# A change to a kernel

A Trainium2 kernel in raw Bass for eight cores. Each change is traced through the code before it is run; then its result is given, and at the end why.

## The inputs

From the reference program:

~~~python
D_MODEL = 1024
BATCH = 1
SEQ = 1024
DEPTH = 2
DEC_BATCH = 8
DEC_SEQ = 4
PAST_LEN = 4096
PAGE_SIZE = 128
D_CONV_A = D_MODEL // 2
D_CONV_B = D_MODEL // 2
CONV_A_WIDTH = 31
CONV_B_WIDTH = 3
N_HEADS = 8
Q_LORA = 384
KV_LORA = 256
QK_NOPE = 128
QK_ROPE = 64
V_DIM = 128
ROPE_THETA = 10000.0
SM_SCALE = (QK_NOPE + QK_ROPE) ** -0.5
Q_BLOCK = 128
D_FF = -(-8 * D_MODEL // (3 * 256)) * 256
N_CONV_LAYERS = (DEPTH + 1) // 2
N_MLA_LAYERS = DEPTH // 2
RMS_EPS = 1e-6
LN_EPS = 1e-5
kernel_name = "hybrid_conformer_shortconv_mla_decoder_step"
~~~

The reference program's inputs, by name, type and shape, before any split over the cores:

~~~text
x_prompt: float32 [1, 1024, 1024]
x_sample: float32 [8, 4, 1024]
state_conv_a: float32 [1, 8, 30, 512]
state_conv_b: float32 [1, 8, 2, 512]
cache_kv_latent: float32 [1, 320, 128, 256]
cache_k_rope: float32 [1, 320, 128, 64]
page_table: int32 [8, 32]
mix_pre_gain: float32 [2, 1024]
mix_post_gain: float32 [2, 1024]
ffn_pre_gain: float32 [2, 1024]
ffn_post_gain: float32 [2, 1024]
w_ffn_gate: float32 [2, 1024, 2816]
w_ffn_up: float32 [2, 1024, 2816]
w_ffn_down: float32 [2, 2816, 1024]
w_in_conv: float32 [1, 1024, 2560]
conv_a_w: float32 [1, 31, 512]
conv_a_b: float32 [1, 512]
ln_a_gain: float32 [1, 512]
ln_a_bias: float32 [1, 512]
conv_b_w: float32 [1, 3, 512]
w_out_conv: float32 [1, 1024, 1024]
w_in_mla: float32 [1, 1024, 704]
q_norm_gain: float32 [1, 384]
w_uq: float32 [1, 384, 1536]
kv_norm_gain: float32 [1, 256]
w_uk: float32 [1, 256, 8, 128]
w_uv: float32 [1, 256, 8, 128]
w_o_mla: float32 [1, 1024, 1024]
~~~

## The kernel

This version passes the check below. Parts that the changes do not touch are left out, as marked.

~~~python
from contextlib import ExitStack
import numpy as np
import concourse.bass as bass
from concourse import mybir
F32 = mybir.dt.float32
F32R = mybir.dt.float32r
I32 = mybir.dt.int32
U32 = mybir.dt.uint32
ALU = mybir.AluOpType
ACT = mybir.ActivationFunctionType
AX_X = mybir.AxisListType.X
CORES = 8
STATE_STORES, LATENT_STORES, OUT_STORES = 4, 4, 2
P = 128
SEQ = 1024
DEC_BATCH, DEC_SEQ = 1, 4
SAMPLE = DEC_BATCH * DEC_SEQ
TOKENS = SEQ + SAMPLE
OWN = SEQ // CORES
OWN_TOKENS = OWN + SAMPLE
OWN_FIRST = CORES - 1
GROUPS = 3
GW = 344
ALL_GROUPS = [slice(g * GW, min((g + 1) * GW, TOKENS)) for g in range(GROUPS)]
# ... lines 25 to 29 left out
CC = CHAN // P
TAPS_A, TAPS_B = 31, 3
PAD_A, PAD_B = TAPS_A - 1, TAPS_B - 1
# ... lines 33 to 35 left out
QT = SEQ // P
# ... lines 37 to 43 left out
ROW_CONV_B = 64
# ... lines 45 to 49 left out
PARAM_ROWS = ROW_KVN + LC
TAP_ROWS = TAPS_A * CC
# ... lines 52 to 62 left out
class Norm:
    POOL_SHARE = 3
    def __init__(self, nc, ctx, c, tag, units, space=None, total=None, ready=None, folds=0):
# ... lines 66 to 68 left out
        squares, self.rstd = space or [ctx.enter_context(nc.sbuf_tensor(f"norm_{n}_{tag}", [P, size], F32))[:]
                                       for n, size in (("squares", 2 * half), ("rstd", c.gw))]
        self.squares = [squares[:, j * half:(j + 1) * half].rearrange("p (k n) -> p k n", n=c.gw) for j in range(2)]
        self.total = total or ctx.enter_context(nc.psum_tensor(f"total_{tag}", [P, c.gw], F32))
# ... lines 73 to 117 left out
    def fold(self, dve, u):
        n = self.c.widths[self.units[u][0]]
        (first, rest), chunks = self.squares, self.units[u][3]
        for i in range(self.folds):
# ... lines 122 to 127 left out
            dve.tensor_tensor(first[:, 0:chunks, 0:n], first[:, 0:chunks, 0:n], rest[:, 0:chunks, 0:n], ALU.add).then_inc(self.folded, 1)
    def sum(self, pe, u):
# ... lines 130 to 138 left out
        for k, x in enumerate(chunks):
            mm = pe.matmul(self.total[:, 0:n], self.c.ones[:], x, start=(k == 0), stop=(k == len(chunks) - 1))
        mm.then_inc(self.summed, 1)
    def root(self, act, u, *free):
# ... lines 143 to 146 left out
        act.activation(self.rstd[:, 0:n], self.total[:, 0:n], ACT.Sqrt, bias=self.c.eps[:, 0:1],
# ... lines 148 to 153 left out
    def scale(self, dve, u, between=lambda: None):
# ... lines 155 to 160 left out
        if col is None:
            at, rstd = c.groups[g], self.rstd[:, 0:n].unsqueeze(1).to_broadcast([P, chunks, n])
            dve.tensor_tensor(dst[:, 0:chunks, at], src[:, 0:chunks, at], rstd, ALU.mult).then_inc(self.scaled, 1)
            return
        for k in range(chunks):
            ins = dve.scalar_tensor_tensor(out=dst[:, k, c.groups[g]], in0=src[:, k, c.groups[g]], scalar=c.param[:, col + k:col + k + 1],
                                           in1=self.rstd[:, 0:n], op0=ALU.mult, op1=ALU.mult)
# ... lines 168 to 176 left out
    def share(self, eng, u, part):
# ... lines 178 to 181 left out
        if kind == "post":
            eng.wait_ge(self.scaled, u + 1)
            eng.tensor_tensor(c.y[:, a:b, at], c.y[:, a:b, at], dst[:, a:b, at], ALU.add).then_inc((self.residual_pool, self.residual_dve)[part], 1)
# ... lines 185 to 204 left out
class Stream:
# ... lines 206 to 219 left out
    def fold(self, pool, n):
        if self.gains(n) is not None:
# ... lines 222 to 224 left out
            pool.tensor_tensor(self.c.raw[r][:], self.c.raw[r][:], gain, ALU.mult).then_inc(self.folded, 1)
# ... lines 226 to 266 left out
def load_stage(nc, c, t):
    XRING, LEAD, DIAGONALS = 5, 2, 4
    with ExitStack() as ctx:
# ... lines 270 to 274 left out
        SQUARES = 4
# ... lines 276 to 330 left out
        def _(act):
            def square(i):
                if i == QT:
                    act.wait_ge(tail_landed, 16)
                    out, src, total = squares[i % SQUARES][0:SAMPLE], tail_rows[:], square_sum[0:SAMPLE, QT:QT + 1]
                else:
                    act.wait_ge(landed[i % XRING], 16 * (i // XRING + 1))
                    out, src, total = squares[i % SQUARES], rows[:, i % XRING, :], square_sum[:, i:i + 1]
                if i >= SQUARES:
                    act.wait_ge(squared, i - SQUARES + 1)
                act.activation(out, src, ACT.Square, accum_out=total).then_inc(squared, 1)
# ... lines 342 to 348 left out
            def high(i):
                if i == QT:
                    act.wait_ge(small_turned, 1)
                    act.copy(c.hi[:, :, SEQ:TOKENS], sample_columns(NORMED_SAMPLE)).then_inc(hi_set, 1)
# ... lines 353 to 369 left out
        def _(pool):
# ... lines 371 to 374 left out
            for i in range(QT):
# ... lines 376 to 378 left out
                pool.tensor_tensor(gained[i % 2], rows[:, i % XRING, :], gain, ALU.mult).then_inc(gained_set, 1)
# ... lines 380 to 382 left out
            pool.tensor_tensor(gained_tail, tail_rows[:], gain[0:SAMPLE], ALU.mult).then_inc(gained_set, 1)
        @block.vector
        def _(dve):
            def invert(i):
# ... lines 387 to 391 left out
                    dve.wait_ge(normed, 2 * (i - DIAGONALS) + 2)
                dve.tensor_scalar(out[:], c.ident[0:p, 0:p], rstd[0:p, i:i + 1], None, ALU.mult).then_inc(diagonal_set, 1)
            def keep(i):
                dve.wait_ge(turned, 2 * i + 1)
                dve.tensor_copy(c.y[:, 0:4, i * P:(i + 1) * P], plain_bank[0][:].rearrange("p (k n) -> p k n", k=4)).then_inc(kept[0], 1)
            def low(i):
                for half in range(2):
                    at = c.hi[:, 4 * half:4 * half + 4, i * P:(i + 1) * P]
                    dve.wait_ge(hi_set, 2 * i + half + 1)
                    dve.tensor_tensor(c.lo[:, 4 * half:4 * half + 4, i * P:(i + 1) * P],
                                      normed_bank[2 * (i % 2) + half][:].rearrange("p (k n) -> p k n", k=4), at.bitcast(F32),
                                      ALU.subtract).then_inc(lo_set, 1)
            dve.wait_ge(ident_landed, 16)
            for i in range(-LEAD, QT):
                if i + LEAD <= QT:
                    invert(i + LEAD)
                if i >= 0:
                    keep(i)
                    low(i)
            dve.wait_ge(small_turned, 1)
            dve.tensor_copy(c.param[:], param_bank[:, 0:PARAM_ROWS + TAP_ROWS]).then_inc(small_kept, 1)
            dve.wait_ge(hi_set, 2 * QT + 1)
            dve.tensor_copy(c.y[:, :, SEQ:TOKENS], sample_columns(0)).then_inc(small_kept, 1)
            dve.tensor_copy(c.state[:], small_bank[:, STATES:STATES + CC * ST].rearrange("p (k n) -> p k n", k=CC)).then_inc(small_kept, 1)
            dve.tensor_tensor(c.lo[:, :, SEQ:TOKENS], sample_columns(NORMED_SAMPLE), c.hi[:, :, SEQ:TOKENS].bitcast(F32),
                              ALU.subtract).then_inc(lo_set, 1)
        @block.tensor
        def _(pe):
            def turn(i):
                pe.wait_ge(landed[i % XRING], 16 * (i // XRING + 1))
                for half in range(2):
                    if i:
                        pe.wait_ge(kept[half], i)
                    for k in range(4):
                        mm = pe.transpose(plain_bank[half][:, k * P:(k + 1) * P], rows[:, i % XRING, (4 * half + k) * P:(4 * half + k + 1) * P], c.ident[:])
                    mm.then_inc(turned, 1)
            def turn_scaled(i):
                pe.wait_ge(diagonal_set, i + 1)
                pe.wait_ge(gained_set, i + 1)
                for half in range(2):
                    if i >= 2:
                        pe.wait_ge(lo_set, 2 * (i - 2) + half + 1)
                    for k in range(4):
                        mm = pe.matmul(normed_bank[2 * (i % 2) + half][:, k * P:(k + 1) * P], gained[i % 2][:, (4 * half + k) * P:(4 * half + k + 1) * P],
                                       diagonal[i % DIAGONALS][:], start=True, stop=True)
                    mm.then_inc(normed, 1)
            pe.wait_ge(ident_landed, 16)
            turn(0)
            turn_scaled(0)
            for i in range(1, QT):
                turn(i)
                turn_scaled(i)
            pe.wait_ge(small_landed, 16 * 13)
            pe.transpose(param_bank[:, 0:PARAM_ROWS], param_rows[:], c.ident[0:PARAM_ROWS, 0:PARAM_ROWS])
            pe.transpose(param_bank[:, PARAM_ROWS:PARAM_ROWS + TAP_ROWS], tap_rows[:], c.ident[0:TAP_ROWS, 0:TAP_ROWS])
            for k in range(CC):
                at = STATES + k * ST
                pe.transpose(small_bank[:, at:at + PAD_A], state_a[:, k * P:(k + 1) * P], c.ident[0:PAD_A, 0:PAD_A])
                pe.transpose(small_bank[:, at + PAD_A:at + ST], state_b[:, k * P:(k + 1) * P], c.ident[0:PAD_B, 0:PAD_B])
            for k in range(DC):
                pe.transpose(small_bank[:, k * SAMPLE:(k + 1) * SAMPLE], tail_rows[:, k * P:(k + 1) * P], c.ident[0:SAMPLE, 0:SAMPLE])
            pe.wait_ge(diagonal_set, QT + 1)
            pe.wait_ge(gained_set, QT + 1)
            for k in range(DC):
                at = NORMED_SAMPLE + k * SAMPLE
                mm = pe.matmul(small_bank[:, at:at + SAMPLE], gained_tail[:, k * P:(k + 1) * P], tail_diagonal[:], start=True, stop=True)
            mm.then_inc(small_turned, 1)
def conv_stage(nc, c, t):
    mix = c.acc
    with ExitStack() as ctx:
        sb = lambda n, s, d=F32: ctx.enter_context(nc.sbuf_tensor(n, s, d))
        sem = lambda n: nc.alloc_semaphore(n)
        ps = lambda n, s: ctx.enter_context(nc.psum_tensor(n, s, F32))
        gates = sb("gates", [P, 4, TOKENS])
        sig, val = [gates[:, j, :] for j in (0, 1)], [gates[:, j, :] for j in (2, 3)]
        cg, bi, bg = (gates[:, j, :] for j in range(3))
        apad = sb("a_prompt", [P, CC, PAD_A + SEQ])
        apad_s, zpad_s = sb("a_sample", [P, CC, PAD_A + DEC_SEQ]), sb("z_sample", [P, CC, PAD_B + DEC_SEQ])
        zpad = [sb("z_prompt", [P, PAD_B + SEQ])[:], gates[:, 3, 0:PAD_B + SEQ]]
        flat = apad[:].rearrange("p k n -> p (k n)")
# ... lines 472 to 479 stand in the diff
        pads_set, tails_kept, chunk_added = sem("pads_set"), sem("tails_kept"), sem("chunk_added")
        early_set, early_added, sample_multiplied, sample_summed = (sem(n) for n in ("early_tap_set", "early_tap_added", "sample_taps_set", "sample_taps_summed"))
        early_hi, silu_done = sem("first_mix_hi"), sem("ln_silu_done")
        SHARES = ((0, Norm.POOL_SHARE), (Norm.POOL_SHARE, DC))
        def early_low(eng, part):
            a, b = SHARES[part]
            eng.wait_ge(early_hi, part + 1)
            eng.tensor_tensor(c.lo[:, a:b, c.groups[0]], mix[:, a:b, c.groups[0]], c.hi[:, a:b, c.groups[0]].bitcast(F32), ALU.subtract)
        summed, mean_set, centred, squared, summed2, root_set, rstd_set, scaled = (sem(f"ln_{n}") for n in (
            "summed", "mean_set", "centred", "squared", "summed_squares", "root_set", "rstd_set", "scaled"))
        stream = Stream(nc, c, "conv", conv_and_out_views(t), lambda n: n % RAW if n < CONV_BLOCKS else OUT_SLOT[n - CONV_BLOCKS], first=RAW)
        block = ctx.enter_context(nc.Block())
        AHEAD = CONV_BLOCKS + 2
        place = {what: n for n, what in enumerate(CONV_SEQ)}
        LN_SUMS, LN_SQUARES = place[C_GATE, CC - 1], place[B_IN, CC - 1]
        chunk_sum = mix[:, DC - 1, :]
        sample_taps = chunk_sum[:, 0:CC * DEC_SEQ * TAPS_A].rearrange("p (k s w) -> p k s w", k=CC, s=DEC_SEQ)
        PER_BLOCK = 3
        EARLY_TAPS, EARLY_FROM = (0, 6, 9, 12), (0, 3, 5, 8)
        early = {}
        for i in range(CC):
            for w in range(EARLY_TAPS[i]):
                early.setdefault(EARLY_FROM[i] + w // PER_BLOCK, []).append((i, w))
        early_order = sum((early[n] for n in sorted(early)), [])
        early_scratch = [mix[:, CC + 1 + j, 0:SEQ] for j in range(2)]
        CUT = EARLY_TAPS[CC - 1] + (TAPS_A - EARLY_TAPS[CC - 1]) // 2
        def early_adds(i, w):
            return sum(v > 0 for _, v in early_order[:early_order.index((i, w))])
        def taps_by_dve(i, w=TAPS_A):
            return sum(TAPS_A - EARLY_TAPS[x] for x in range(i)) + w - EARLY_TAPS[i]
        def wait_taken(eng, what):
            eng.wait_ge(taken, GROUPS * (place[what] + 1))
        @block.sync
        def _(sp):
            for n in range(RAW, AHEAD):
                stream.load(sp, n)
        @block.tensor
        def _(pe):
            def sum_squares(pe, g):
                pe.wait_ge(squared, g + 1)
                for k in range(CC):
                    mm = pe.matmul(sum_bank[g][:, 0:c.widths[g]], c.ones[:], squares[g % 2][:, k, 0:c.widths[g]], start=(k == 0), stop=(k == CC - 1))
                mm.then_inc(summed2, 1)
            for n in range(CONV_BLOCKS):
                if n == LN_SUMS:
                    for g in range(GROUPS):
                        pe.wait_ge(chunk_added, CC - 1)
                        if g:
                            pe.wait_ge(mean_set, g)
                        pe.matmul(total[:, 0:c.widths[g]], c.ones[:], chunk_sum[:, c.groups[g]], start=True, stop=True).then_inc(summed, 1)
                stream.wait(pe, n)
                for g in range(GROUPS):
                    if n >= 2:
                        pe.wait_ge(taken, GROUPS * (n - 2) + g + 1)
                    stream.product(pe, bank[n % 2][g][:, 0:c.widths[g]], n, c, g).then_inc(done, 1)
                    if (n, g) == (LN_SUMS, 1):
                        sum_squares(pe, 0)
                        pe.wait_ge(mean_set, GROUPS)
                        sum_squares(pe, 1)
                    if (n, g) == (LN_SQUARES, 0):
                        pe.wait_ge(root_set, 1)
                        sum_squares(pe, 2)
        @block.scalar
        def _(act):
            def take(n):
                s, i = CONV_SEQ[n]
                if s in (A_GATE, A_VAL) and i >= 2:
                    act.wait_ge(glu_done, 2 * (i - 1))
                if (s, i) == (C_GATE, 0):
                    act.wait_ge(glu_done, 2 * CC)
                if s in (C_GATE, B_IN) and i:
                    act.wait_ge(z_done, 2 * i)
                if s == B_GATE and i:
                    act.wait_ge(b_done, GROUPS * i)
                dst = {A_GATE: sig[i % 2], A_VAL: val[i % 2], C_GATE: cg, B_IN: bi, B_GATE: bg}[s]
                for g in range(GROUPS):
                    if (n, g) == (LN_SUMS, 0):
                        square(0)
                        square(1)
                    if (n, g) == (LN_SUMS, 2):
# ... lines 560 to 567 left out
                    if n == CONV_BLOCKS - 1 and g == GROUPS - 1:
                        split_first()
                    act.wait_ge(done, GROUPS * n + g + 1)
                    act.activation(dst[:, c.groups[g]], bank[n % 2][g][:, 0:c.widths[g]], ACT.Sigmoid if s == A_GATE else ACT.Copy).then_inc(taken, 1)
            def square(g):
# ... lines 573 to 575 left out
                act.activation(squares[g % 2][:, :, 0:c.widths[g]], mix[:, 0:CC, c.groups[g]], ACT.Square).then_inc(squared, 1)
            def root(g):
                act.wait_ge(summed2, g + 1)
                act.activation(rstd[g][:, 0:c.widths[g]], sum_bank[g][:, 0:c.widths[g]], ACT.Sqrt, bias=c.eps[:, 1:2], scale=1.0 / CHAN).then_inc(root_set, 1)
            def silu(g):
                act.wait_ge(scaled, g + 1)
                for k in range(CC):
                    act.activation(mix[:, k, c.groups[g]], mix[:, k, c.groups[g]], ACT.Silu, bias=c.param[:, ROW_LN_B + k:ROW_LN_B + k + 1],
                                   scale=c.param[:, ROW_LN_G + k:ROW_LN_G + k + 1]).then_inc(silu_done, 1)
            def split_first():
                act.wait_ge(done, GROUPS * (CONV_BLOCKS - 1) + 1)
                act.wait_ge(silu_done, CC)
                for a, b in SHARES:
                    if b > CC:
                        act.wait_ge(b_done, GROUPS * (CC - 1) + 1)
                    act.copy(c.hi[:, a:b, c.groups[0]], mix[:, a:b, c.groups[0]]).then_inc(early_hi, 1)
            def early_tap(i, w):
                act.wait_ge(glu_done, 2 * i + 2)
                wcol = c.param[:, PARAM_ROWS + w * CC + i:PARAM_ROWS + w * CC + i + 1]
                if w == 0:
                    act.activation(mix[:, i, 0:SEQ], apad[:, i, 0:SEQ], ACT.Identity, bias=c.param[:, ROW_BIAS_A + i:ROW_BIAS_A + i + 1],
                                   scale=wcol).then_inc(early_set, 1)
                else:
                    m = early_adds(i, w)
                    if m >= 2:
                        act.wait_ge(early_added, m - 1)
                    act.activation(early_scratch[m % 2], apad[:, i, w:w + SEQ], ACT.Copy, scale=wcol).then_inc(early_set, 1)
            for n in range(CONV_BLOCKS):
                take(n)
                for i, w in early.get(n, []):
                    early_tap(i, w)
                if RAW <= n + RAW < AHEAD:
                    stream.high(act, n + RAW, done, GROUPS * n + GROUPS)
                if n == LN_SQUARES:
                    silu(2)
        @block.gpsimd
        def _(pool):
            pool.memset(apad[:, :, 0:PAD_A], 0.0).then_inc(pads_set, 1)
            pool.memset(zpad[0][:, 0:PAD_B], 0.0).then_inc(pads_set, 1)
            pool.tensor_copy(apad_s[:, :, 0:PAD_A], c.state[:, :, 0:PAD_A]).then_inc(pads_set, 1)
            pool.tensor_copy(zpad_s[:, :, 0:PAD_B], c.state[:, :, PAD_A:PAD_A + PAD_B]).then_inc(pads_set, 1)
            for n, (s, i) in enumerate(CONV_SEQ):
                if s == A_VAL:
                    wait_taken(pool, (A_VAL, i))
                    pool.tensor_tensor(apad[:, i, PAD_A:], val[i % 2][:, 0:SEQ], sig[i % 2][:, 0:SEQ], ALU.mult).then_inc(glu_done, 1)
                    pool.tensor_tensor(apad_s[:, i, PAD_A:], val[i % 2][:, SEQ:TOKENS], sig[i % 2][:, SEQ:TOKENS], ALU.mult).then_inc(glu_done, 1)
                if (s, i) == (C_GATE, 0):
                    pool.wait_ge(glu_done, 2 * CC)
                    pool.wait_ge(pads_set, 4)
                    pool.tensor_copy(c.tails[:, :, 0:PAD_A], apad[:, :, SEQ:SEQ + PAD_A]).then_inc(tails_kept, 1)
                    pool.tensor_copy(c.tails[:, :, PAD_A:2 * PAD_A], apad_s[:, :, DEC_SEQ:]).then_inc(tails_kept, 1)
                    pool.memset(zpad[1][:, 0:PAD_B], 0.0).then_inc(pads_set, 1)
                    for x in range(DEC_SEQ):
                        pool.tensor_tensor(sample_taps[:, :, x, :], apad_s[:, :, x:x + TAPS_A],
                                           c.param[:, PARAM_ROWS:PARAM_ROWS + TAP_ROWS].rearrange("p (w k) -> p k w", k=CC),
                                           ALU.mult).then_inc(sample_multiplied, 1)
                if (s, i) in ((C_GATE, 1), (C_GATE, 2)):
                    if i > 1:
                        pool.wait_ge(chunk_added, i - 1)
                    pool.wait_ge(tap, taps_by_dve(i))
                    pool.wait_ge(sample_summed, 2)
                    pool.tensor_tensor(chunk_sum, mix[:, 0, :] if i == 1 else chunk_sum, mix[:, i, :], ALU.add).then_inc(chunk_added, 1)
                for x, w in early.get(n, []):
                    if w:
                        m = early_adds(x, w)
                        pool.wait_ge(early_set, early_order.index((x, w)) + 1)
                        pool.wait_ge(early_added, m)
                        pool.tensor_tensor(mix[:, x, 0:SEQ], mix[:, x, 0:SEQ], early_scratch[m % 2], ALU.add).then_inc(early_added, 1)
                if s == B_IN:
                    wait_taken(pool, (B_IN, i))
                    if i >= 2:
                        pool.wait_ge(b_done, GROUPS * (i - 1))
                        pool.wait_ge(tails_kept, 2 * i)
                    pool.tensor_tensor(zpad[i % 2][:, PAD_B:], cg[:, 0:SEQ], bi[:, 0:SEQ], ALU.mult).then_inc(z_done, 1)
                    pool.tensor_tensor(zpad_s[:, i, PAD_B:], cg[:, SEQ:TOKENS], bi[:, SEQ:TOKENS], ALU.mult).then_inc(z_done, 1)
                    pool.wait_ge(z_done, 2 * i + 2)
                    o = 2 * PAD_A
                    pool.tensor_copy(c.tails[:, i, o:o + PAD_B], zpad[i % 2][:, SEQ:SEQ + PAD_B]).then_inc(tails_kept, 1)
                    pool.tensor_copy(c.tails[:, i, o + PAD_B:o + 2 * PAD_B], zpad_s[:, i, DEC_SEQ:]).then_inc(tails_kept, 1)
                if n + RAW < AHEAD:
                    stream.low(pool, n + RAW)
            early_low(pool, 0)
# ... lines 658 to 675 stand in the diff
                dve.tensor_reduce(out, sample_taps, AX_X, ALU.add).then_inc(sample_summed, 1)
                dve.wait_ge(sample_summed, 1)
                bias = c.param[:, ROW_BIAS_A:ROW_BIAS_A + CC].unsqueeze(2).to_broadcast([P, CC, DEC_SEQ])
                dve.tensor_tensor(out, out, bias, ALU.add).then_inc(sample_summed, 1)
            def short_convolve(i):
                dve.wait_ge(z_done, 2 * i + 2)
                dve.wait_ge(pads_set, 5)
                for w in range(TAPS_B):
                    wcol = c.param[:, ROW_CONV_B + w * CC + i:ROW_CONV_B + w * CC + i + 1]
                    for part, (src, out) in enumerate(((zpad[i % 2][:, w:w + SEQ], mix[:, CC + i, 0:SEQ]),
                                                       (zpad_s[:, i, w:w + DEC_SEQ], mix[:, CC + i, SEQ:TOKENS]))):
                        if w == 0:
                            dve.tensor_scalar(out, src, wcol, None, ALU.mult).then_inc(tap_b, 1)
                        else:
                            dve.wait_ge(tap_b, 2 * TAPS_B * i + 2 * w + part - 1)
                            dve.scalar_tensor_tensor(out=out, in0=src, scalar=wcol, in1=out, op0=ALU.mult, op1=ALU.add).then_inc(tap_b, 1)
                dve.wait_ge(tap_b, 2 * TAPS_B * (i + 1))
                for g in range(GROUPS):
                    dve.wait_ge(taken, GROUPS * place[B_GATE, i] + g + 1)
                    at = c.groups[g]
                    dve.tensor_tensor(mix[:, CC + i, at], mix[:, CC + i, at], bg[:, at], ALU.mult).then_inc(b_done, 1)
            def across(x, g):
                return x[:, 0:c.widths[g]].unsqueeze(1).to_broadcast([P, CC, c.widths[g]])
            dve.wait_ge(pads_set, 4)
            convolve(0)
            convolve(1)
            sum_sample_taps()
            convolve(2)
            short_convolve(0)
            convolve(3, CUT)
            short_convolve(1)
            convolve(3, TAPS_A, CUT)
            dve.wait_ge(tails_kept, 2)
            dve.wait_ge(chunk_added, CC - 2)
            dve.wait_ge(tap, taps_by_dve(CC - 1))
            dve.tensor_tensor(chunk_sum, chunk_sum, mix[:, CC - 1, :], ALU.add).then_inc(chunk_added, 1)
            for g in range(GROUPS):
                dve.wait_ge(summed, g + 1)
                if g:
                    dve.wait_ge(centred, g)
                dve.tensor_scalar(mean[:, 0:c.widths[g]], total[:, 0:c.widths[g]], 1.0 / CHAN, None, ALU.mult).then_inc(mean_set, 1)
                dve.wait_ge(mean_set, g + 1)
                part = mix[:, 0:CC, c.groups[g]]
                dve.tensor_tensor(part, part, across(mean, g), ALU.subtract).then_inc(centred, 1)
            short_convolve(2)
            for g in range(GROUPS):
                dve.wait_ge(root_set, g + 1)
                r = rstd[g][:, 0:c.widths[g]]
                dve.reciprocal(r, r).then_inc(rstd_set, 1)
                dve.wait_ge(rstd_set, g + 1)
                part = mix[:, 0:CC, c.groups[g]]
                dve.tensor_tensor(part, part, across(rstd[g], g), ALU.mult).then_inc(scaled, 1)
            short_convolve(3)
            early_low(dve, 1)
def out_stage(nc, c, t):
    EARLY, BANKS = 2, 7
    LATE = list(range(EARLY, DC))
    LAST = [2, 6, 3, 4, 5, 7]
    G0, G1, G2 = range(GROUPS)
    tiles = [(m, g) for m in range(EARLY) for g in range(GROUPS)] + [(m, g) for g in (G0, G1) for m in LATE] + [(m, G2) for m in LAST]
    FFN = DC
    with ExitStack() as ctx:
        sb = lambda n, s, d=F32: ctx.enter_context(nc.sbuf_tensor(n, s, d))
        sem = lambda n: nc.alloc_semaphore(n)
        more = [[sb(f"w_out_{n}{j}", [P, DC, P], F32R) for j in range(3)] for n in ("hi", "lo")]
        hi_slots, lo_slots = c.w_hi, c.w_lo
        c.w_hi, c.w_lo = hi_slots + more[0], lo_slots + more[1]
        squares = sb("out_squares", [P, DC * GW])
        rows = [squares[0:n, j * CHAN:(j + 1) * CHAN] for j, n in enumerate((PAD_A, PAD_A, PAD_B, PAD_B))]
        ring = [ctx.enter_context(nc.psum_tensor(f"out_ring{j}", [P, 512], F32)) for j in range(BANKS)]
        done, taken, hi_set, lo_pool, lo_dve = sem("out_done"), sem("out_taken"), sem("mix_hi"), sem("mix_lo_pool"), sem("mix_lo_dve")
        turned, turned_kept, stored = sem("state_turned"), sem("state_kept"), c.stored
        def ready(eng, g):
            eng.wait_ge(taken, max(n for n, x in enumerate(tiles) if x[1] == g) + 1)
        norm = Norm(nc, ctx, c, "out0", [(G0, "post", c.acc, DC, ROW_MIX_POST, c.acc), (G0, "pre", c.y, DC, None, c.acc),
                                         (G1, "post", c.acc, DC, ROW_MIX_POST, c.acc)],
                    space=(squares[:], sb("out_rstd", [P, GW])[:]), ready=ready, folds=2)
        views, ffn = conv_and_out_views(t), ffn_views(t, 0)
        stream = Stream(nc, c, "out", lambda raw, n: views(raw, n) if n < CONV_BLOCKS + DC else ffn(raw, n - CONV_BLOCKS - DC),
                        lambda n: OUT_SLOT[n - CONV_BLOCKS] if n < CONV_BLOCKS + DC else FFN_FIRST_SLOTS[n - CONV_BLOCKS - DC], first=CONV_BLOCKS + 2,
# ... lines 756 to 770 left out
        def _(pe):
            started = set()
            for n, (m, g) in enumerate(tiles):
                if m not in started:
                    started.add(m)
                    stream.wait(pe, CONV_BLOCKS + m)
                if 1 <= n < GROUPS:
# ... lines 778 to 792 left out
        def _(act):
            for g in range(1, GROUPS):
# ... lines 795 to 800 left out
            def take(n):
                m, g = tiles[n]
                act.wait_ge(done, n + 1)
                if n == 0:
                    act.wait_ge(lo_pool, GROUPS - 1)
                    act.wait_ge(lo_dve, GROUPS - 1)
                act.copy(c.acc[:, m, c.groups[g]], ring[n % BANKS][:, 0:c.widths[g]]).then_inc(taken, 1)
            def high(m):
                stream.high(act, CONV_BLOCKS + m, *((done, GROUPS * (m - 6) + GROUPS) if m >= 6 else ()))
# ... lines 810 to 833 left out
        def _(pool):
# ... lines 835 to 838 left out
            for g in range(1, GROUPS):
# ... lines 840 to 850 left out
        def _(dve):
            for g in range(1, GROUPS):
# ... lines 853 to 901 left out
class OwnQueries:
    PIECES = GROUPS + 1
    def __init__(self, nc, norm, c, own, stream, first, bank, space):
# ... lines 905 to 908 left out
        self.bank = columns(bank[:, 0:QC * OWN_TOKENS])
# ... lines 910 to 915 left out
    def columns(self, g):
        cols = self.c.groups[g]
        stop = min(cols.stop, SEQ)
        pieces = [(slice(cols.start // CORES, stop // CORES), slice(OWN_FIRST, stop - cols.start, CORES))]
        return pieces + [(slice(OWN, OWN_TOKENS), slice(SEQ - cols.start, TOKENS - cols.start))] * (cols.stop > SEQ)
# ... lines 921 to 923 left out
    def pick_root(self, dve, rstd, g):
        dve.wait_ge(self.norm.residual_dve, GROUPS)
        for own_columns, columns in self.columns(g):
            dve.tensor_copy(self.rstd[:, 0, own_columns], rstd[:, columns]).then_inc(self.root_picked, 1)
    def pick_residual(self, act):
        act.wait_ge(self.norm.residual_dve, GROUPS)
        act.wait_ge(self.picked, self.PIECES)
        act.copy(self.own.y_kept, self.y)
    def pe(self, pe):
        pe.wait_ge(self.picked, self.PIECES)
        for j in range(QC):
            n = self.first + j
            self.stream.wait_folded(pe, n)
            for k in range(DC):
                mm = pe.matmul(self.bank[:, j, :], self.c.raw[n % RAW][:, k, :], self.y[:, k, :], start=(k == 0), stop=(k == DC - 1))
        mm.then_inc(self.done, 1)
    def dve(self, dve):
        dve.wait_ge(self.done, 1)
        dve.wait_ge(self.root_picked, self.PIECES)
        dve.tensor_tensor(self.own.acc, self.bank, self.rstd.to_broadcast([P, QC, OWN_TOKENS]), ALU.mult)
def ffn_stage(nc, c, own, t):
    G = GROUPS
# ... lines 946 to 949 left out
    def before(f, g):
# ... lines 951 to 955 left out
    with ExitStack() as ctx:
        sb = lambda n, s, d=F32: ctx.enter_context(nc.sbuf_tensor(n, s, d))
        sem = lambda n: nc.alloc_semaphore(n)
        ps = lambda n: ctx.enter_context(nc.psum_tensor(n, [P, 512], F32))
# ... lines 960 to 963 left out
        squares = sb("ffn_squares", [P, DC * GW])
        space = (squares[:], sb("ffn_rstd", [P, GW])[:])
        gate_bank, up_bank, down_bank = [ps(f"gate_bank{g}") for g in range(G)], [ps(f"up_bank{g}") for g in range(G)], [ps(f"down_bank{j}") for j in range(2)]
# ... lines 967 to 1019 left out
        def _(pe):
            def half(f, g, name, bank, used, done):
                stream.wait(pe, block_at[name, f])
                if f:
                    pe.wait_ge(used, before(f, g))
                stream.product(pe, bank[g][:, 0:c.widths[g]], block_at[name, f], c, g).then_inc(done, 1)
# ... lines 1026 to 1088 left out
        def _(act):
            def high(n):
                stream.high(act, n, *slot_free(n))
            def silu(f, g):
# ... lines 1093 to 1097 left out
                if f:
                    act.wait_ge(hid_lo_set, before(f, g))
# ... lines 1100 to 1181 left out
        def _(dve):
            def scale_gate(f):
                part, n = c.groups[LATE_GROUP], c.widths[LATE_GROUP]
                dve.wait_ge(gate_done, at[f, LATE_GROUP] + 1)
                if f:
                    dve.wait_ge(hid_lo_set, before(f, LATE_GROUP))
                dve.tensor_tensor(hidden[:, part], gate_bank[LATE_GROUP][:, 0:n], norm.rstd[:, 0:n], ALU.mult).then_inc(gate_scaled, 1)
            def scale_silu(f):
                part, n = c.groups[LATE_GROUP], c.widths[LATE_GROUP]
                dve.wait_ge(silu_done, at[f, LATE_GROUP] + 1)
                dve.tensor_tensor(hidden[:, part], hidden[:, part], norm.rstd[:, 0:n], ALU.mult).then_inc(silu_scaled, 1)
            def multiply(f, g):
# ... lines 1194 to 1198 left out
                dve.tensor_tensor(hidden[:, c.groups[g]], up_bank[g][:, 0:c.widths[g]], hidden[:, c.groups[g]], ALU.mult).then_inc(hidden_set, 1)
# ... lines 1200 to 1203 left out
            def add(n):
# ... lines 1205 to 1210 left out
                else:
                    dve.wait_ge(down_added, down_at[q - 1, m, g] + 1)
                    dve.tensor_tensor(out, out, part, ALU.add).then_inc(down_added, 1)
# ... lines 1214 to 1234 left out
            for q in range(1, FFN_PAIRS):
                for f in (2 * q, 2 * q + 1):
                    scale_gate(f)
                    if f == 2 * q:
                        for n in range(DC * G):
                            add((q - 1) * DC * G + n)
# ... lines 1241 to 1246 left out
            for n in range(LAST_DOWN, len(down_tiles)):
                add(n)
# ... lines 1249 to 1264 left out
            for g in range(G):
# ... lines 1266 to 1268 left out
                for n, (b, tile_group) in enumerate(key_tiles):
                    if tile_group == g:
                        dve.wait_ge(key_done, n + 1)
                        dve.tensor_tensor(c.acc[:, b, c.groups[g]], key_banks[n % len(key_banks)][:, 0:c.widths[g]],
                                                key_norm.rstd[:, 0:c.widths[g]], ALU.mult).then_inc(key_taken, 1)
# ... lines 1274 to 1277 left out
def latent_stage(nc, c, own, t, k):
    with ExitStack() as ctx:
# ... lines 1280 to 1285 left out
        rot = [ctx.enter_context(nc.psum_tensor(f"key_rotated{g}", [P, GW], F32)) for g in range(GROUPS)]
        bank = [ctx.enter_context(nc.psum_tensor(f"latent_turn{j}", [P, 512], F32)) for j in range(2)]
        key_norms = [Norm(nc, ctx, c, f"keys{g}", [(g, "plain", c.acc, LC, ROW_KVN, k.latent)],
                          (sb(f"key_squares{g}", [P, LC * GW])[:], sb(f"key_rstd{g}", [P, GW])[:]), rot[g]) for g in range(GROUPS)]
# ... lines 1290 to 1300 left out
        uses.append(([(k.latent[:, l, SEQ:TOKENS], P, l * P) for l in range(LC)], SAMPLE, KV_LORA, k.new_rows[:]))
# ... lines 1302 to 1304 left out
        uses.append(([(k.key[0:ROPE, SEQ:TOKENS], ROPE, 0)], SAMPLE, ROPE, key_rows[0:SAMPLE, QT, :]))
        @block.scalar
        def _(act):
# ... lines 1308 to 1311 left out
            for n, (_, rows, columns, dst) in enumerate(uses):
                act.wait_ge(turned, n + 1)
                act.copy(dst, bank[n % 2][0:rows, 0:columns]).then_inc(kept, 1)
        @block.tensor
        def _(pe):
# ... lines 1317 to 1319 left out
            for g in range(GROUPS):
                pe.wait_ge(key_norms[g].root_set, 1)
                pe.matmul(rot[g][:, 0:c.widths[g]], swap[:], raw[:, c.groups[g]], start=True, stop=True).then_inc(rotated, 1)
            for n, (sources, out_rows, _, _) in enumerate(uses):
# ... lines 1324 to 1330 left out
                for src, rows, at in sources:
                    mm = pe.transpose(bank[n % 2][0:out_rows, at:at + rows], src, c.ident[0:rows, 0:rows])
                mm.then_inc(turned, 1)
        @block.vector
        def _(dve):
            dve.wait_ge(index_landed, 32)
            for n, per_page in enumerate((2 * RUNS_PER_PAGE, 2 * RUNS_PER_PAGE, RUNS_PER_PAGE)):
                dve.tensor_scalar(k.run_ids[:, n:n + 1], pages[:], float(per_page), offset[:, n:n + 1], ALU.mult, ALU.add)
# ... lines 1339 to 1341 left out
            for g in range(GROUPS):
                dve.wait_ge(rotated, g + 1)
                dve.tensor_tensor(by_sin[:, c.groups[g]], rot[g][:, 0:c.widths[g]], sin[:, c.groups[g]], ALU.mult).then_inc(sin_set, 1)
            dve.wait_ge(sin_set, GROUPS)
            dve.wait_ge(cos_set, 1)
            dve.tensor_tensor(k.key[:], by_cos[:], by_sin[:], ALU.add).then_inc(key_set, 1)
        @block.gpsimd
        def _(pool):
            pool.wait_ge(consts, 48)
            pool.tensor_tensor(by_cos[:], raw, cos[:], ALU.mult).then_inc(cos_set, 1)
# ... lines 1352 to 1368 left out
def query_stage(nc, c, own, t, k):
    RING = 6
    with ExitStack() as ctx:
# ... lines 1372 to 1428 left out
        def keep(eng, who, copy):
            for n, ((what, i), keeper) in enumerate(items):
# ... lines 1431 to 1438 left out
                elif what == "swap":
                    if i == 0:
                        eng.wait_ge(consts, 32)
                    eng.tensor_tensor(by_sin[:, i, :], b[:, 0:OWN_TOKENS], sin[:], ALU.mult).then_inc(kept[who], 1)
# ... lines 1443 to 1453 left out
        def _(dve):
# ... lines 1455 to 1462 left out
            for j in range(2):
                half = slice(j * ROPE, (j + 1) * ROPE)
                for g in range(QT):
                    q = slice(g * k.per, (g + 1) * k.per)
                    dve.tensor_tensor(k.q_rope[half, g, j::2, :], by_cos[half, :, q], by_sin[half, :, q], ALU.add).then_inc(rope_set, 1)
            dve.tensor_tensor(k.q_rope_s[:], by_cos[:, :, OWN:], by_sin[:, :, OWN:], ALU.add).then_inc(rope_set, 1)
        @block.gpsimd
        def _(pool):
            pool.memset(k.q_rope[:], 0.0).then_inc(zeroed, 1)
            pool.wait_ge(consts, 32)
            for p in range(HEADS // 2):
                pool.wait_ge(*kept_by(place(("rope", p))))
                pool.tensor_tensor(by_cos[:, p, :], q_raw[:, p, :], cos[:], ALU.mult).then_inc(cos_set, 1)
def attention_stage(nc, c, own, t, k):
    with ExitStack() as ctx:
        sb = lambda n, s, d=F32: ctx.enter_context(nc.sbuf_tensor(n, s, d))
        sem = lambda n: nc.alloc_semaphore(n)
        ps = lambda n, s: ctx.enter_context(nc.psum_tensor(n, s, F32))
        causal, front = sb("causal_sb", [P, P]), sb("front_sb", [P, CORES])
        prob, probT = [sb(f"prob{j}", [P, SEQ]) for j in range(2)], [sb(f"prob_turned{j}", [P, QT, P]) for j in range(2)]
        out_rows = [sb(f"attended_rows{j}", [P, KV_LORA]) for j in range(2)]
        top, bias, total, inv = (sb(n, [P, QT]) for n in ("row_max", "row_bias", "row_total", "row_inverse"))
        score = [ps(f"score{j}", [P, SEQ]) for j in range(2)]
        turn_bank, out_bank = [ps(f"prob_bank{j}", [P, 512]) for j in range(2)], [ps(f"attended{j}", [P, 512]) for j in range(2)]
# ... lines 1487 to 1540 left out
        def _(act):
            def exponential(g):
# ... lines 1543 to 1546 left out
                act.activation(prob[g % 2][:, 0:n], score[g % 2][:, 0:n], ACT.Exp, bias=bias[:, g:g + 1], scale=SM_SCALE,
                               accum_out=total[:, g:g + 1]).then_inc(exp_done, 1)
# ... lines 1549 to 1576 left out
        def _(dve):
            def bound(g):
                n = (g + 1) * P
                dve.wait_ge(scored, g + 1)
                dve.tensor_tensor(score[g % 2][:, g * P:n], score[g % 2][:, g * P:n], causal[:], ALU.add).then_inc(masked, 1)
                if g == 0:
                    dve.wait_ge(masked, 1)
                dve.tensor_tensor(score[g % 2][:, 0:CORES], score[g % 2][:, 0:CORES], front[:], ALU.add).then_inc(masked, 1)
# ... lines 1585 to 1587 left out
                dve.tensor_scalar(bias[:, g:g + 1], top[:, g:g + 1], -SM_SCALE, None, ALU.mult).then_inc(biased, 1)
# ... lines 1589 to 1591 left out
            for g in range(QT):
# ... lines 1593 to 1595 left out
                dve.reciprocal(inv[:, g:g + 1], total[:, g:g + 1]).then_inc(inverted, 1)
# ... lines 1597 to 1600 left out
                dve.tensor_scalar(out_rows[g % 2][:], out_bank[g % 2][:, 0:KV_LORA], inv[:, g:g + 1], None, ALU.mult).then_inc(out_set, 1)
def sample_stage(nc, c, own, t, k):
    PER = 4
    PAIRS = RUN // (2 * PER)
    ROWS = HEADS * DEC_SEQ
    HALF = PER * P
    KEYS = 2 * HALF
    with ExitStack() as ctx:
        sb = lambda n, s, d=F32: ctx.enter_context(nc.sbuf_tensor(n, s, d))
        sem = lambda n: nc.alloc_semaphore(n)
        ps = lambda n, s: ctx.enter_context(nc.psum_tensor(n, s, F32))
# ... lines 1612 to 1624 left out
        ring = [ps(f"turn_bank{s}", [P, HALF]) for s in range(4)]
        score = [ps(f"s_score{s}", [P, HALF]) for s in range(2)]
        out_bank, work = ps("s_out", [ROWS, KV_LORA]), ps("s_work", [P, 512])
        spread_max, total, new_score = work[:, 0:P], work[0:ROWS, P:P + 1], work[0:ROWS, 160:160 + SAMPLE]
# ... lines 1629 to 1658 left out
        def _(pe):
# ... lines 1660 to 1662 left out
            def turn_keys(m):
                for (_, _, what), _ in keys_uses(m):
                    wait_free(pe, ("keys", m, what))
                    bank = bank_of(("keys", m, what))
                    for i in range(PER):
# ... lines 1668 to 1673 left out
                        mm = pe.transpose(bank[:, i * P:(i + 1) * P], src, c.ident[:])
                    mm.then_inc(turned, 1)
            def score_pair(m):
# ... lines 1677 to 1689 left out
                if m == PAIRS - 1:
                    for l in range(LC):
                        pe.matmul(new_score, k.q_lat_s[:, l].rearrange("p h s -> p (h s)"), k.latent[:, l, SEQ:TOKENS],
                                  start=(l == 0), stop=False)
                    mm = pe.matmul(new_score, rope_both[:, 0].rearrange("p h s -> p (h s)"), k.key[:, SEQ:TOKENS], start=False, stop=True)
# ... lines 1695 to 1724 left out
            pe.matmul(total, own_query[:, 1, :], row_total[:], start=True, stop=True).then_inc(batch_done, 1)
# ... lines 1726 to 1751 left out
        def _(dve):
# ... lines 1753 to 1767 left out
            dve.tensor_tensor(scores[0:ROWS, KEYS:KEYS + SAMPLE], new_score, new_mask[:], ALU.add).then_inc(score_kept, 1)
# ... lines 1769 to 1771 left out
            dve.tensor_scalar(diagonal[:], c.ident[:], row_max[:], None, ALU.mult).then_inc(diagonal_set, 1)
# ... lines 1773 to 1775 left out
            dve.tensor_tensor(own_max[:], query_max[:], own_query[:, 0, :], ALU.mult).then_inc(own_set, 1)
            dve.wait_ge(own_set, 1)
            dve.tensor_reduce(bias[:], own_max[:], AX_X, ALU.add).then_inc(biased, 1)
# ... lines 1779 to 1781 left out
            dve.reciprocal(inv[:], total).then_inc(inverted, 1)
            dve.wait_ge(inverted, 1)
            dve.tensor_scalar(out_rows[:], out_bank[:], inv[:], None, ALU.mult).then_inc(out_set, 1)
            keep(dve, "dve", dve.tensor_copy, ("out",), own.o_lat[:, :, :, OWN:],
                 lambda b: b[:, 0:LC * ROWS].rearrange("p (l h s) -> p l h s", l=LC, h=HEADS))
def own_layer_stage(nc, c, t):
# ... lines 1788 to 1791 left out
    N = c.tokens
    with ExitStack() as ctx:
        sb = lambda n, s, d=F32: ctx.enter_context(nc.sbuf_tensor(n, s, d))
        sem = lambda n: nc.alloc_semaphore(n)
        ps = lambda n, s: ctx.enter_context(nc.psum_tensor(n, s, F32))
# ... lines 1797 to 1801 left out
        chunk_bank = [ps(f"chunks{b}", [P, PER, N]) for b in range(BANKS)]
        gate_bank, up_bank = ([ps(f"own_{n}{s}", [P, 512]) for s in range(2)] for n in ("gate", "up"))
        total = ps("own_total", [P, N])
# ... lines 1805 to 1809 left out
        norm = Norm(nc, ctx, c, "own", [(0, "post", c.acc, DC, ROW_MIX_POST + DC, c.acc), (0, "late", c.y, DC, None, c.y)], space, total)
        gained, gate_scaled, silu_scaled = sem("own_gained"), sem("own_gate_scaled"), sem("own_silu_scaled")
        rstd = norm.rstd[:, 0:N]
        out_norm = Norm(nc, ctx, c, "out", [(0, "post", c.acc, DC, ROW_FFN_POST + DC, c.acc)], space, total)
# ... lines 1814 to 1836 left out
        def _(pe):
# ... lines 1838 to 1852 left out
            def half(f, name, w, bank, used, done):
# ... lines 1854 to 1859 left out
                for k in range(DC):
                    mm = pe.matmul(bank[f % 2][:, 0:N], w[s][:, k, j * P:(j + 1) * P], c.acc[:, k, :], start=(k == 0), stop=(k == DC - 1))
# ... lines 1862 to 1883 left out
            for i, (_, at, width) in enumerate(tiles):
                for half_row in range(2):
                    bank = (gate_bank, up_bank)[half_row][i]
                    for n in range(4):
                        mm = pe.transpose(bank[0:width, n * P:(n + 1) * P], c.y[:, 4 * half_row + n, at:at + width], c.ident[:])
# ... lines 1889 to 1912 left out
        def _(dve):
# ... lines 1914 to 1922 left out
            dve.tensor_tensor(c.acc[:], c.y[:], gain, ALU.mult).then_inc(gained, 1)
            norm.invert(dve, 1)
            for f in range(FC):
# ... lines 1926 to 1928 left out
                dve.tensor_tensor(hidden[f % 2][:], gate_bank[f % 2][:, 0:N], rstd, ALU.mult).then_inc(gate_scaled, 1)
                dve.wait_ge(silu_done, f + 1)
                dve.tensor_tensor(hidden[f % 2][:], hidden[f % 2][:], rstd, ALU.mult).then_inc(silu_scaled, 1)
                dve.wait_ge(up_done, f + 1)
                dve.wait_ge(silu_scaled, f + 1)
                dve.tensor_tensor(hidden[f % 2][:], up_bank[f % 2][:, 0:N], hidden[f % 2][:], ALU.mult).then_inc(hidden_set, 1)
# ... lines 1935 to 1994 left out
_OUTS = [("y_prompt", (OWN, D)), ("y_sample", (SAMPLE, D)),
         ("new_conv_a_prompt", (PAD_A, CHAN)), ("new_conv_a_sample", (PAD_A, CHAN)),
         ("new_conv_b_prompt", (PAD_B, CHAN)), ("new_conv_b_sample", (PAD_B, CHAN)),
         ("new_kv_latent_prompt", (SEQ, KV_LORA)), ("new_kv_latent_sample", (SAMPLE, KV_LORA)),
         ("new_k_rope_prompt", (SEQ, ROPE)), ("new_k_rope_sample", (SAMPLE, ROPE))]
def _constants():
# ... lines 2001 to 2020 left out
    for core in range(CORES):
        front = OWN_FIRST - core
        pos = np.concatenate([np.maximum(np.arange(SEQ) - front, 0), PAGES * PAGE + step]).astype(f)
        ang = (inv_freq[:, None] * pos[None, :]).astype(f)
        cos, sin = (np.ascontiguousarray(np.tile(fn(ang), (P // half, 1))) for fn in (np.cos, np.sin))
        mine = np.concatenate([np.arange(OWN_FIRST, SEQ, CORES), SEQ + step])
# ... lines 2027 to 2032 left out
def kernel(**inputs):
# ... lines 2034 to 2041 left out
    for core in range(CORES):
        front = OWN_FIRST - core
        x = np.zeros((SEQ, D), given["x_prompt"].dtype)
        x[front:] = given["x_prompt"][0, :SEQ - front]
# ... lines 2046 to 2059 left out
    return (np.stack(out["y_prompt"], axis=1).reshape(1, SEQ, D), np.stack(out["y_sample"]),
# ... lines 2061 to 2064 left out
~~~

## The check

Each version is built for the chip and then run in the instruction-level simulator with its race detector on. The run must end, and the outputs must be finite and agree with the reference within bounds. A version can fail by a data race, a semaphore race, a deadlock, NaN or inf, wrong values, a read of memory that it has not written, or a refusal by the build. The simulator fills memory that was never written with NaN and refuses most reads of bytes that still belong to an earlier tile.

## Change 1, to the kernel above

~~~diff
--- before.py
+++ after.py
@@ -472,8 +472,9 @@
         squares = [flat[:, j * CC * GW:(j + 1) * CC * GW].rearrange("p (k n) -> p k n", k=CC) for j in range(2)]
         rest = 2 * CC * GW
         mean, rstd = flat[:, rest:rest + GW], [flat[:, rest + (1 + g) * GW:rest + (2 + g) * GW] for g in range(GROUPS)]
-        bank = [[ps(f"proj{j}{g}", [P, GW]) for g in range(GROUPS)] for j in range(2)]
-        total, total2 = ps("ln_total", [P, GW]), ps("ln_total2", [P, GW])
+        bank = [[ps(f"proj{j}{g}", [P, 512]) for g in range(GROUPS)] for j in range(2)]
+        tap_sum = ps("tap_sum", [P, SEQ])
+        total, total2 = tap_sum[:, 0:GW], tap_sum[:, SEQ // 2:SEQ // 2 + GW]
         sum_bank = (total2, total, total2)
         done, taken = sem("projected"), sem("products_taken")
         glu_done, z_done, z_used, b_done, tap, tap_b = sem("glu_done"), sem("z_done"), sem("z_used"), sem("b_done"), sem("tap_added"), sem("tap_b_added")
@@ -658,18 +659,22 @@
         @block.vector
         def _(dve):
             def convolve(i, stop=TAPS_A, start=0):
-                out = mix[:, i, 0:SEQ]
                 dve.wait_ge(glu_done, 2 * i + 2)
                 for w in range(max(start, EARLY_TAPS[i]), stop):
                     wcol = c.param[:, PARAM_ROWS + w * CC + i:PARAM_ROWS + w * CC + i + 1]
+                    out = mix[:, i, 0:SEQ] if w == TAPS_A - 1 else tap_sum[:]
+                    if i and w == EARLY_TAPS[i]:
+                        dve.wait_ge(tap, taps_by_dve(i, w))
                     if w == 0:
                         dve.tensor_scalar(out, apad[:, i, w:w + SEQ], wcol, c.param[:, ROW_BIAS_A + i:ROW_BIAS_A + i + 1], ALU.mult, ALU.add).then_inc(tap, 1)
                         continue
                     if w == EARLY_TAPS[i]:
                         dve.wait_ge(early_added, early_adds(i, w - 1) + 1)
+                        before = mix[:, i, 0:SEQ]
                     else:
                         dve.wait_ge(tap, taps_by_dve(i, w))
-                    dve.scalar_tensor_tensor(out=out, in0=apad[:, i, w:w + SEQ], scalar=wcol, in1=out, op0=ALU.mult, op1=ALU.add).then_inc(tap, 1)
+                        before = tap_sum[:]
+                    dve.scalar_tensor_tensor(out=out, in0=apad[:, i, w:w + SEQ], scalar=wcol, in1=before, op0=ALU.mult, op1=ALU.add).then_inc(tap, 1)
             def sum_sample_taps():
                 out = mix[:, 0:CC, SEQ:TOKENS]
                 dve.wait_ge(sample_multiplied, DEC_SEQ)
~~~

### Trace

1. The diff, hunk by hunk.
 - Hunk 1a: the six `proj{j}{g}` PSUM tensors grow from `[P, GW]` to `[P, 512]`.
 - Hunk 1b: tensors `ln_total` and `ln_total2` go. `tap_sum` `[P, SEQ]` comes in, and `total` and `total2` become its columns 0:344 and 512:856. `sum_bank` keeps its form.
 - Hunk 2a: `convolve` writes `tap_sum` on every tap except w = 30, which writes `mix[:, i, 0:SEQ]`.
 - Hunk 2b: a new wait on `tap` at the first vector tap of chunks 1 to 3.
 - Hunk 2c: `in1` becomes `before`, which is `mix` at the first vector tap of chunks 1 to 3 and `tap_sum` otherwise.

2. PSUM space. Each `proj` tensor is 512 x 4 = 2048 bytes, and six of them take 12288. `tap_sum` is 1024 x 4 = 4096. The sum is 16384 bytes per partition, exactly the 8 banks of 2 KiB in the Trainium skill's page "PSUM — Partial Sum Buffer". Does another PSUM tensor live in this stage? The lines through the opening of the block are printed and contain no further `ps(`. `out_stage` uses seven `[P, 512]` tensors plus a norm total, so nothing persistent holds a bank there. It fits with zero spare.

3. Bank placement. The six `proj` tensors are each one whole bank, and `tap_sum` is exactly two. Column 512 of `tap_sum` starts at byte 2048, so `total` is in its first bank and `total2` in its second. A matmul of at most 344 columns ends at column 856, below 1024, so no matmul output crosses a bank. Whole banks for each tensor also keep the vector engine's long accesses to `tap_sum` out of any bank into which PE writes `bank[n % 2][g]` or which ACT reads in `take`.

4. Handles against views. `total` and `total2` are now access patterns. Their uses are `total[:, 0:c.widths[g]]` and `sum_bank[g][:, 0:c.widths[g]]`, a further slice of a view. `flat[:, ...]` and `rstd[g][:, ...]` are sliced twice the same way, so the form is legal.

5. Operands, chunk 0. `EARLY_TAPS[0]` is 0, so w = 0 runs `tensor_scalar` from `apad` (SBUF) with two pointer scalars from `c.param`, output `tap_sum[:]` in fp32. That is a 4-byte write, which the PSUM page permits to VectorE. For w = 1..29, `in0` is `apad` in SBUF, `in1` and `out` are `tap_sum`. Could that break the rule of at most one PSUM tensor input? Only `in1` is in PSUM; the scalar is SBUF. At w = 30, `in1` is `tap_sum` and `out` is `mix`, again one PSUM input.

6. Does one vector instruction over two banks work? `out` covers 1024 columns, banks 6 and 7. The page "SBUF — State Buffer" reports VectorE reads and writes of PSUM whose pattern continues in the next bank of the same partition. In and out are the same addresses element by element, as with the in-place `score` additions in `bound`. This closes.

7. Read after write along chunk 0. w = 0 is the first write of `tap_sum`, so nothing unwritten is read. At w = 1 the wait is `taps_by_dve(0, 1)` = 1. At w = 15 it is 15; at w = 30 it is 30. Each equals the number of taps issued before, so the previous write has completed. After w = 30, `tap` reaches 31.

8. Chunk change. Can chunk 1's first tap overwrite `tap_sum` while chunk 0's last still reads it? `EARLY_TAPS[1]` is 6. At w = 6 the added line `dve.wait_ge(tap, taps_by_dve(i, w))` gives 31 + 6 - 6 = 31, all of chunk 0. Chunk 1 issues 25 taps and ends at 56. Chunk 2 starts at w = 9, waits 31 + 25 + 0 = 56, issues 22 and ends at 78. Chunk 3 starts at w = 12, waits 78, issues 19 and ends at 97. Closed by the added line for every chunk. Only vector taps increment `tap` in the printed lines, and the waited increments come from instructions already issued on the same queue, so no cycle and no ambiguous count arises.

9. The early partial sum. At w = 6 of chunk 1, `before` is `mix[:, 1, 0:SEQ]`. Its writers are ACT's w = 0 `Identity` activation and the Pool additions. `dve.wait_ge(early_added, early_adds(i, w - 1) + 1)` covers the last addition for the chunk, index w = 5, and Pool itself waits on `early_set` and `early_added`. The sum enters `tap_sum` once, and w = 7 uses `tap_sum`. No tap is lost or doubled. Chunks 2 and 3 go the same way with last early taps 8 and 11.

10. The split chunk 3. CUT = 12 + 19 // 2 = 21. `convolve(3, CUT)` runs w = 12..20 and leaves the partial in `tap_sum`; `tap` reaches 78 + 9 = 87. `short_convolve(1)` writes `mix[:, 5]` and no PSUM. The second call begins at w = 21, which is not 12, so the wait is `taps_by_dve(3, 21)` = 87 and `before` is `tap_sum`. The last tap, w = 30, waits 96 and writes `mix[:, 3, 0:SEQ]`. Does `sum_sample_taps` between chunks 1 and 2 disturb anything? It writes columns SEQ:TOKENS of `mix` only.

11. Readers of `mix` before the last tap. `mix[:, 0, 0:SEQ]` now stays without its result until w = 30. Pool's `chunk_sum` at `(C_GATE, 1)` waits `taps_by_dve(1)` = 56, and at `(C_GATE, 2)` waits 78, after chunk 2's last tap. The vector addition of chunk 3 waits `taps_by_dve(CC - 1)` = 97. No printed reader takes `mix[:, i]` earlier, apart from chunk i's own first vector tap, which the `tap` chain orders before w = 30.

12. Reuse of `tap_sum` as `total`. Can PE write bank 6 while a tap is in flight? PE at LN_SUMS waits `chunk_added` for CC - 1 = 3. Pool supplies 1 and 2; the vector engine's third follows `dve.wait_ge(tap, taps_by_dve(CC - 1))` = 97, so every read and write of `tap_sum` is finished. `total2` is first written by `sum_squares(pe, 0)`, later on PE's queue and behind `squared`. No vector tap follows that third addition.

13. The sums among themselves. Group 1's `total` matmul waits `mean_set` 1, so the mean read is done. `sum_squares(pe, 1)` into `total` waits `mean_set` 3. `sum_squares(pe, 2)` into `total2` waits `root_set` 1. In between, ACT's root of group 0 reads bank 7 and PE or the vector engine uses bank 6; the banks are distinct. Stale data and bits left in the banks do not enter: each group opens with `start=True`, which overwrites. The squares, mean and roots overlay `apad` through `flat`; a mean write follows the third chunk addition, so all tap reads of `apad` have ended. The waits at the head of `square` are left out, but the diff leaves the meaning of `tap` and its final count unchanged.

14. Weighing. Space is exact at eight banks, every operand is legal, and fp32 accumulation keeps the same addition order. The riskiest new access is the first tap of a chunk overwriting `tap_sum` under the previous chunk's last read, closed by the added `dve.wait_ge(tap, taps_by_dve(i, w))`. Next is PE's write of `total`, closed by `chunk_added` at 3 behind `tap` at 97. The forecast is that the version passes.

Verdict before the run: it passes the check (chance of passing: 95 in 100).

### Result

The version passed the check. It also gave the right result on a Trainium2 chip.

## Why change 1 passed

A near version deadlocked:

~~~text
DeadlockException: Deadlock detected!
simulate(): machine quiescent with 18 timeline(s) still parked — deadlock:
  core 0 I-1650: parked on SemWait { wait: SyncWait { sync_type: semaphore, id: 130, ant_name: Some("weights_lo_conv"), wait_mode: sem_ge_imm, wait_value: Some(12), wait_reg: None }, receive_overhead_ns: 12 }
  core 0 I-2318: parked on SemWait { wait: SyncWait { sync_type: semaphore, id: 113, ant_name: Some("early_tap_added"), wait_mode: sem_ge_imm, wait_value: Some(22), wait_reg: None }, receive_overhead_ns: 8 }
[cut]
~~~

From that version to this one:

~~~diff
--- before.py
+++ after.py
@@ -664,6 +664,6 @@
                     wcol = c.param[:, PARAM_ROWS + w * CC + i:PARAM_ROWS + w * CC + i + 1]
                     out = mix[:, i, 0:SEQ] if w == TAPS_A - 1 else tap_sum[:]
-                    if w == EARLY_TAPS[i] and taps_by_dve(i):
-                        dve.wait_ge(tap, taps_by_dve(i))
+                    if i and w == EARLY_TAPS[i]:
+                        dve.wait_ge(tap, taps_by_dve(i, w))
                     if w == 0:
                         dve.tensor_scalar(out, apad[:, i, w:w + SEQ], wcol, c.param[:, ROW_BIAS_A + i:ROW_BIAS_A + i + 1], ALU.mult, ALU.add).then_inc(tap, 1)
~~~

The riskiest point is where one chunk hands `tap_sum` to the next. The old kernel accumulated each chunk in its own `mix[:, i, 0:SEQ]`, so its first tap needed no wait on the previous chunk. Now the first vector tap of chunks 1 to 3 overwrites a shared buffer that the previous chunk's last tap reads. `dve.wait_ge(tap, taps_by_dve(i, w))` orders the two at 31, 56 and 78, each already owed by earlier instructions.

The near version used `taps_by_dve(i)`, whose default `w=TAPS_A` gives the end count of chunk i itself. It also applied to chunk 0: its first tap waited for 31, which only that tap and its 30 successors could supply. The vector queue stopped there. Pool likely stopped at `pool.wait_ge(tap, taps_by_dve(i))` for `(C_GATE, 1)`, needing 56. The parked wait on `early_tap_added` for 22 fits ACT's `m - 1` with m = 23, tap w = 11 of chunk 3, with Pool's additions short of it. PE's wait on `weights_lo_conv` for 12 likely follows from Pool's stopped `stream.low`. The message names no vector wait in the part shown; the cause comes from the code: a wait placed before an instruction may not need that instruction's own increment.

The trace in hindsight. The forecast was right. Step 8 decided it: the recount gives 31, 56, 78 and a final 97. Step 11 overstates: "No printed reader takes `mix[:, i]` earlier, apart from chunk i's own first vector tap". Pool's early additions also read `mix[:, x, 0:SEQ]`; for chunks 1 to 3 the vector wait on `early_added`, at 5, 13 and 24, places them before that first tap, so nothing is harmed. Step 13 names the heads of `square` as left out; its claim about the squares over `apad` rests partly there. The chip pass settles the doubt about one fp32 vector instruction over both banks of `tap_sum` for this kernel, and the build settles the eight-bank fit.

To carry over. When per-chunk accumulators become one shared buffer, check that each chunk's first write waits for the previous chunk's last read. Evaluate the wait's count, default arguments included, at the first chunk to see that it does not count the waiting instruction's own chunk.
